# A change to a kernel

A Trainium2 kernel in raw Bass. Each change is traced through the code before it is run; then its result is given, and at the end why.

## The inputs

From the reference program:

~~~python
D_MODEL = 1024
BATCH = 1
SEQ = 256
DEPTH = 2
CHUNK = 64
N_MIXERS = 2
N_SSD_LAYERS = (DEPTH + 1) // 2
N_ATTN_LAYERS = DEPTH // 2
EPS = 1e-6
SSD_EXPAND = 2
SSD_D_INNER = SSD_EXPAND * D_MODEL
SSD_HEAD_DIM = 64
SSD_HEADS = SSD_D_INNER // SSD_HEAD_DIM
SSD_GROUPS = 4
SSD_HEADS_PER_GROUP = SSD_HEADS // SSD_GROUPS
SSD_STATE = 128
SSD_CONV = 4
SSD_CONV_CH = SSD_D_INNER + 2 * SSD_GROUPS * SSD_STATE
SSD_IN = SSD_D_INNER + SSD_CONV_CH + SSD_HEADS
ATTN_HEADS = 8
ATTN_HEAD_DIM = D_MODEL // ATTN_HEADS // 2
ATTN_V_DIM = 2 * ATTN_HEAD_DIM
ATTN_IN = 3 * D_MODEL
ROPE_THETA = 500000.0
ROPE_DIM = ATTN_HEAD_DIM // 4
Q_BLOCK = 128
D_FF = 2816
FFN_CONV = 3
N_A = DEPTH // 2
N_B = DEPTH - N_A
MEM_LEN = 256
MEM_HEADS = 4
MEM_HEAD_DIM = D_MODEL // 8
MEM_WIDTH = MEM_HEADS * MEM_HEAD_DIM
CONV_DIM = D_MODEL
CONV_WIDTH = 3
FOX_HEADS = 8
FOX_HEAD_DIM = D_MODEL // FOX_HEADS
FOX_WIDTH = FOX_HEADS * FOX_HEAD_DIM
D_FF_2 = ((8 * D_MODEL // 3 + 255) // 256) * 256
def setup_inputs(seed=0):
    out = dict(first_inputs(seed))
    for name, value in second_inputs(seed + 1).items():
        if name != "x":
            out[name + "_2"] = value
    return out
def setup_inputs(seed=0):
    import zlib
    import numpy as np
    out = dict(_drawn_inputs(seed))
    spreads = {}
    factors = {'ssd_conv_b': 2.775,
     'attn_q_norm_g': 2.885,
     'attn_k_norm_g': 2.957,
     'attn_lk1': 3.189,
     'attn_lk2': 5.004,
     'attn_subln_g': 3.048,
     'ffn_conv_b': 3.653,
     'ffn_norm_2': 4.304,
     'mix_norm_2': 2.909,
     'mem_norm_2': 8.0,
     'kv_norm_2': 8.0,
     'final_norm_2': 2.731}
    for name, (base, spread) in spreads.items():
        noise = np.random.default_rng([zlib.crc32(name.encode()), seed]).standard_normal(out[name].shape)
        drawn = base * np.exp(spread * noise) if base else spread * noise
        out[name] = __import__('jax').numpy.asarray(drawn.astype(out[name].dtype))
    for name, factor in factors.items():
        out[name] = (out[name] * factor).astype(out[name].dtype)
    return out
~~~

## The kernel

This version passes the check below. Parts that the changes do not touch are left out, as marked.

~~~python
import math
from contextlib import ExitStack, contextmanager
import numpy as np
import concourse.bass as bass
from concourse import mybir
F32 = mybir.dt.float32
F32R = mybir.dt.float32r
I32 = mybir.dt.int32
ACT = mybir.ActivationFunctionType
ALU = mybir.AluOpType
AX_X = mybir.AxisListType.X
P = 128
T = 256
TH = T // P
D = 1024
DK = D // P
EPS = 1e-6
RING = 3
SSD_ORDER = [("xbc", j) for j in (8, 9, 10, 11, 0, 1)] + [("z", 0), ("xbc", 2), ("xbc", 3), ("z", 1), ("xbc", 4), ("xbc", 5),
             ("z", 2), ("xbc", 6), ("xbc", 7), ("z", 3)]
GATE_PARTS = (6, 7, 7, 7, 5)
# ... lines 22 to 27 left out
KV_PARTS = (4, 3) * 8
# ... lines 29 to 32 left out
JOINT_UPS = (3, 3, 2, 2, 2, 2, 2, 2, 2, 2, 2)
# ... lines 34 to 37 left out
SSD_INNER, SSD_GROUPS, SSD_STATE, SSD_HEADS, SSD_HD, SSD_TAPS = 2048, 4, 128, 32, 64, 4
# ... lines 39 to 43 left out
SSD_XBC = SSD_INNER + 2 * SSD_GROUPS * SSD_STATE
FF = 2816
FT = FF // P
FU = FT // 2
ATT_HEADS, ATT_HD = 8, 64
# ... lines 49 to 55 left out
VALUE_COLUMNS = (10, 12, 14)
# ... lines 57 to 59 left out
        self.sem, self.n, self.step, self.loop, self.per = sem, start, step, None, 0
    def value(self, ahead=0):
        v = (self.n + ahead) * self.step
        return v if self.loop is None else v + self.loop * (self.per * self.step)
    def plus(self):
        self.n += 1
        return self.step
    def next(self, n=1):
        self.n += n
        return self.value()
# ... lines 70 to 74 left out
        self.eng, self.sem, self.all = eng, sem, {}
# ... lines 76 to 146 left out
def build_program(nc, A, out):
    with ExitStack() as ctx:
# ... lines 149 to 155 left out
        raw = sb("raw_weights", [P, RING, 2048])
        w_hi = sb("weights_hi", [P, RING, 2048], F32R)
        w_lo = sb("weights_lo", [P, RING, 2048], F32R)
# ... lines 159 to 162 left out
        h_hi, h_lo = h[:, :, 0, :], h[:, :, 1, :]
# ... lines 164 to 186 left out
        S = sb("scratch", [P, 7168])
# ... lines 188 to 196 left out
        ps = ctx.enter_context(nc.psum_tensor("ps", [P, 8, 512], F32))
# ... lines 198 to 229 left out
        v_last = proj[:, 8:16, :].rearrange("p (a k) t -> p a (k t)", a=TH)
# ... lines 231 to 256 left out
        def bank(b, n=2):
# ... lines 258 to 267 left out
        def vcol(name, i):
            return vec[:, bass.ds(COL[name] + i, 1)]
# ... lines 270 to 466 left out
        def _(pe):
# ... lines 468 to 531 left out
            def up_unit(first=False, ks=range(DK), b=None, reused=True, split=True, by_token=False, freed=None):
# ... lines 533 to 541 left out
                for k in ks:
                    if first:
                        pe.wait_ge(h_ready.sem, h_ready.next())
                    for a in range(2):
                        o = ps[:, 4 + s if b is None else b, a * T:(a + 1) * T]
                        if by_token:
# ... lines 548 to 551 left out
                            last = mm(o, h_lo[:, k, tok], wh[:, k, :], start=False, stop=(k == DK - 1),
                                      skip_group_check=True)
# ... lines 554 to 563 left out
            def wide_unit(b, first=False, ks=range(DK), reused=False):
                s = slot[0]
                if ks[0] == 0:
                    pe.wait_ge(lo_split.sem, lo_split.next())
                    if reused:
                        pe.wait_ge(evacuated.sem, evacuated.value(-1))
                    evacuated.n += 1
                wh = w_hi[:, s, :].rearrange("p (k n) -> p k n", k=DK)
                wl = w_lo[:, s, :].rearrange("p (k n) -> p k n", k=DK)
                for k in ks:
                    if first:
                        pe.wait_ge(h_ready.sem, h_ready.next())
                    for a in range(2):
                        mm(ps[:, b + a, :], wh[:, k, a * P:(a + 1) * P], h[:, k, :, :].rearrange("p c t -> p (c t)"),
                           start=(k == 0), stop=False, skip_group_check=True)
                        last = mm(ps[:, b + a, 0:T], wl[:, k, a * P:(a + 1) * P], h_hi[:, k, :],
                                  start=False, stop=(k == DK - 1), skip_group_check=True)
                if ks[-1] == DK - 1:
                    last.then_inc(su_done.sem, su_done.plus())
                    slot[0] = (s + 1) % RING
# ... lines 584 to 588 left out
            def down_unit(first=False, last=False, ms=range(DK), begin=True, end=True):
                s = slot[0]
                if begin:
                    pe.wait_ge(lo_split.sem, lo_split.next())
# ... lines 593 to 595 left out
                for m in ms:
                    o = ps[:, m // 2, (m % 2) * T:(m % 2 + 1) * T]
                    for k in range(2):
                        hi, lo = wh[:, k, m * P:(m + 1) * P], wl[:, k, m * P:(m + 1) * P]
                        mm(o, hi, act_hi[:, s, k, :], start=(first and k == 0 and m % 2 == 0), stop=False,
                           skip_group_check=True)
# ... lines 602 to 629 left out
            def ups(n):
                up_unit(first=True)
                second_up()
                more_ups(n - 2)
            def downs(n):
                down_unit(first=True)
                trips = (n - 2) // RING if n >= 2 + 2 * RING else 0
                if trips:
                    with c.repeat(trips, {lo_split: RING, hid_ready: RING, su_done: RING}):
                        for _ in range(RING):
                            down_unit()
# ... lines 641 to 648 stand in the diff
                    wide_unit(6, ks=range(DK // 2, DK))
# ... lines 650 to 656 stand in the diff
                if before_last_bank:
                    down_unit(first=True, ms=range(DK - 2), end=False)
                    before_last_bank()
                    down_unit(first=True, ms=range(DK - 2, DK), begin=False)
                else:
                    down_unit(first=True)
                with c.repeat(FU - 4, {lo_split: 3, evacuated: 2, su_done: 3, hid_ready: 1}):
                    wide_unit(4, reused=True)
                    wide_unit(6, reused=True)
                    down_unit()
                for _ in range(2):
                    wide_unit(4, reused=True)
                    wide_unit(6, reused=True)
                down_unit()
                down_unit()
                down_unit(last=True)
# ... lines 673 to 703 left out
            def small_product(n):
# ... lines 705 to 710 left out
                last.then_inc(small_done.sem, small_done.plus())
# ... lines 712 to 741 left out
            def state_out(g, b):
                pe.wait_ge(state_ready.sem, state_ready.next())
# ... lines 744 to 758 stand in the diff
                        mm(o[:, P:T], x_tok[g % 2][1][:, h, :], m[:, P:T], start=False, stop=True,
                           skip_group_check=True)
                        last = mm(o[:, 0:P], x_tok[g % 2][0][:, h, :], m[:, 0:P], start=False, stop=True,
                                  skip_group_check=True)
                    last.then_inc(y_done.sem, y_done.plus())
                def parts(t, halfway=lambda: None):
                    if t < len(GATE_PARTS):
                        part = sum(GATE_PARTS[:t])
                        for k in range(part, part + GATE_PARTS[t]):
                            if k == part + GATE_PARTS[t] // 2:
# ... lines 769 to 790 left out
                    last.then_inc(group_sum.sem, group_sum.plus())
                for t in range(SSD_STEPS):
# ... lines 793 to 798 stand in the diff
                        pe.wait_ge(in_ready.sem, in_ready.next(2))
                        turn_x(g + 1, 0, 6)
# ... lines 801 to 888 left out
            pe.wait_ge(half_split.sem, half_split.next())
            up_unit(first=True, ks=range(DK // 2), split=False)
            pe.wait_ge(lo_split.sem, lo_split.next())
            up_unit(first=True, ks=range(DK // 2, DK))
# ... lines 893 to 904 stand in the diff
            small_product(SSD_HEADS)
            more_ups(2)
            turn_small(SSD_HEADS, total=ssd_small_sum)
            up_unit()
# ... lines 909 to 954 left out
            def diff_step(t):
                part = sum(KV_PARTS[:t])
# ... lines 957 to 973 left out
            ffn()
# ... lines 975 to 982 left out
                down_unit(last=(j == 3))
# ... lines 984 to 992 stand in the diff
                mm(ps[0:8, b, 0:P], log_f[:, 0, :], upper[:], start=True, stop=True)
# ... lines 994 to 997 left out
                mm(ps[:, b, T + 8:T + 16], upper[:], log_f[:, 1, :], start=False,
# ... lines 999 to 1005 stand in the diff
            pe.wait_ge(evacuated.sem, evacuated.value(-1))
            def query_parts(t):
                part = sum(JOINT_UPS[:t])
                for k in range(part, part + JOINT_UPS[t]):
                    up_unit(ks=range(k % DK, k % DK + 1), b=JOINT_UP_BANKS[3 + k // DK])
# ... lines 1011 to 1037 left out
        def _(act):
# ... lines 1039 to 1060 left out
            h_hi_made = c("h_hi_made")
            half_made = c("half_made")
            half_sin = c("half_sin")
            hi_split = c("hi_split")
            hidden_ready = c("hidden_ready")
            in_ready = c("in_ready")
            small_done = c("small_done")
# ... lines 1068 to 1124 left out
            def split(s):
                act.wait_ge(landed[s].sem, landed[s].next())
                f(w_hi[:, s, :], raw[:, s, :], ACT.Copy).then_inc(hi_split.sem, hi_split.plus())
            def split_next(trips=1):
                if unit[0] + RING < UNITS:
                    split(slot[0])
                unit[0] += trips
                slot[0] = (slot[0] + 1) % RING
# ... lines 1133 to 1141 left out
            def units(n, work=lambda j, s: None, j0=0, late=lambda j, s: None, **extra):
                trips = n // RING if n >= 2 * RING else 0
                if trips:
                    with c.repeat(trips, per_trip(**{k: RING * v for k, v in extra.items()})) as i:
                        for j in range(RING):
                            act.wait_ge(su_done.sem, su_done.next())
                            s = slot[0]
                            work(i * RING + (j0 + j), s)
                            split_next(trips)
                            late(i * RING + (j0 + j), s)
                for j in range(j0 + trips * RING, j0 + n):
                    one_unit(work, j, late)
# ... lines 1154 to 1166 left out
            def skip(j, s):
                act.wait_ge(evacuated.sem, evacuated.next())
            def logs_and_exps():
                nc.scalar.preload_act_table_set("natural_log_exp_and_others")
            def inverse_root(dst, src, scale):
                f(dst, src, ACT.Ln, bias=eps_col, scale=scale).then_inc(step.sem, step.plus())
# ... lines 1173 to 1177 left out
            def copy_low(w, b):
                f(f_in[:, w, :, :], low_part(b), ACT.Copy).then_inc(low_copied.sem, low_copied.plus())
            def norm(gain, g0, again=False, h=True, stats=True, renew=True, src=x, sq=squares, ahead=False,
                     wide=True, columns=None):
                for b in range(4):
                    if not again:
                        act.wait_ge(x_ready.sem, x_ready.next())
                    for k in (2 * b, 2 * b + 1):
                        if h:
                            f(h_hi[:, k, :], src[:, k, :], ACT.Copy,
                              scale=vcol(gain, g0 + k)).then_inc(h_hi_made.sem, h_hi_made.plus())
                if stats:
                    f(sq, src[:], ACT.Square).then_inc(squares_made.sem, squares_made.plus())
                if renew is True:
                    split_next()
                elif renew:
                    renew()
                if ahead:
                    act.wait_ge(su_done.sem, su_done.next())
                    if wide:
                        copy_low(0, 4)
                    split_next()
                if stats:
                    logs_and_exps()
                    act.wait_ge(stat_done.sem, stat_done.next())
                    inverse_root(rstd[:], ps[:, FFN_STAT if ahead else STAT, 0:T], 1.0 / D).then_inc(rstd_ready.sem, rstd_ready.plus())
                    if columns:
                        root_columns(columns)
            def feed(src, j, s):
                f(act_hi[:, s, :, :], src[:, 2 * j:2 * j + 2, :],
                  ACT.Copy).then_inc(act_hi_made.sem, act_hi_made.plus())
            def downs(n, src, order=None, ready=lambda j: None, fed=0, split_ahead=False):
# ... lines 1210 to 1215 left out
                for j in range(n - 1):
                    act.wait_ge(su_done.sem, su_done.next())
                    if split_ahead:
                        split_next()
                    if j + RING < n:
# ... lines 1221 to 1227 stand in the diff
                        last = f(f_out[:, w, a, :], f_in[:, w, a, :], ACT.Identity,
                                 scale=vcol("ffn_conv_w", conv * 6 * FT + 4 * FT + a + tile),
                                 bias=vcol("ffn_conv_b", conv * 2 * FT + a + tile))
                    last.then_inc(conv_base.sem, conv_base.plus())
                wide = conv is None
                def gate(j, b=4, renewed=False):
                    if not renewed:
                        act.wait_ge(su_done.sem, su_done.next())
                        if wide:
                            copy_low(0, b)
                    act.wait_ge(evacuated.sem, evacuated.next())
                    if conv is None:
                        f(f_out[:, 0, :, :], f_in[:, 0, :, :], ACT.Silu).then_inc(gate_act.sem, gate_act.plus())
                    else:
                        tap_and_bias(0, j * 2)
                    if not renewed:
                        split_next()
# ... lines 1245 to 1255 left out
                def give(s):
                    act.wait_ge(hidden_ready.sem, hidden_ready.next())
                    f(act_hi[:, s, :, :], hidden, ACT.Copy).then_inc(act_hi_made.sem, act_hi_made.plus())
                extra = dict(evacuated=2, gate_act=1, hidden_ready=1, act_hi_made=1)
                if wide:
                    extra.update(low_copied=2)
                if conv is not None:
                    extra.update(conv_base=2, gate_ready=1)
                def trip(j, s, b=4):
                    gate(j, b)
                    up(j)
# ... lines 1267 to 1276 stand in the diff
                unit[0] = u0 + 3 * (FU - 5)
                trip(FU - 3, first)
                for j in (FU - 2, FU - 1):
                    gate(j)
# ... lines 1281 to 1285 left out
            def softmax_attention(kinds, between=lambda n: None):
# ... lines 1287 to 1303 left out
                def copy_turned(n):
# ... lines 1305 to 1307 left out
                    f(probs_t[n % 2][:, 0:nk], ps[:, turned_bank(kind), 0:nk],
                      ACT.Copy).then_inc(probs_copied.sem, probs_copied.plus())
                def copy_out(n):
                    kind, h, _ = steps[n]
                    act.wait_ge(out_done.sem, out_done.next())
                    f(proj[:, attention(kind)[2] + h, :], ps[:, 7, 0:T], ACT.Copy).then_inc(out_read.sem, out_read.plus())
# ... lines 1314 to 1326 left out
            def softplus(sp=sp):
# ... lines 1328 to 1331 left out
                f(sp[2], sp[1], ACT.Exp, scale=-1.0).then_inc(sp_exp.sem, sp_exp.plus())
                act.wait_ge(sp_one.sem, sp_one.next())
                f(sp[4], sp[3], ACT.Ln).then_inc(sp_ln.sem, sp_ln.plus())
            def small_weights():
                act.wait_ge(small_landed.sem, small_landed.next())
                f(small_hi[:], small_raw[:], ACT.Copy).then_inc(small_hi_made.sem, small_hi_made.plus())
# ... lines 1338 to 1348 left out
            def conv_xbc(j, s):
# ... lines 1350 to 1354 left out
                for a in range(2):
                    last = f(o[:, a, :], conv_in[:, a, :], ACT.Identity,
                             scale=vcol("ssd_conv_w", j * 2 + (3 * SSD_XBC // P + a)),
                             bias=vcol("ssd_conv_b", j * 2 + a))
                last.then_inc(conv_base.sem, conv_base.plus())
            def silu_xbc(j, s):
# ... lines 1361 to 1369 stand in the diff
                    f(x[:, 2 * b:2 * b + 2, :], bank(b), ACT.Copy).then_inc(x_ready.sem, 1)
                act.wait_ge(x_ready.sem, x_ready.next())
                for k in (2 * b, 2 * b + 1):
                    f(h_hi[:, k, :], x[:, k, :], ACT.Copy,
                      scale=vcol("norm_mix_g", k)).then_inc(h_hi_made.sem, h_hi_made.plus())
# ... lines 1375 to 1377 left out
            split_half(0).then_inc(half_made.sem, half_made.plus())
            act.wait_ge(setup_read.sem, 1)
            take_input(0)
            take_input(1)
            act.wait_ge(landed[0].sem, landed[0].next())
# ... lines 1383 to 1389 stand in the diff
            act.wait_ge(stat_done.sem, stat_done.next())
            inverse_root(rstd[:], ps[:, STAT, 0:T], 1.0 / D).then_inc(rstd_ready.sem, rstd_ready.plus())
# ... lines 1392 to 1408 left out
            def take_x(g, a, b):
                act.wait_ge(turned.sem, TURNED_BEFORE_X + 2 * g + a + 1)
                f(flat(x_tok[g % 2][a]), ps[:, b, :], ACT.Copy).then_inc(x_taken.sem, x_taken.plus())
            def state_copy(g, b):
                act.wait_ge(state_done.sem, state_done.next())
                f(state[g % 2], ps[:, b, :], ACT.Copy).then_inc(state_ready.sem, state_ready.plus())
# ... lines 1415 to 1448 left out
            def group_root(g):
                rs = group_rs[g % 3]
                act.wait_ge(group_sum.sem, group_sum.next())
                f(rs, ps[:, 5, 0:T], ACT.Ln, bias=eps_col,
                  scale=1.0 / (SSD_INNER // SSD_GROUPS)).then_inc(step.sem, step.plus())
# ... lines 1454 to 1535 left out
            half_h_read = c("half_h_read")
            act.wait_ge(half_h_read.sem, half_h_read.next())
            for k in range(DK):
                if k == DK // 2:
                    act.wait_ge(su_done.sem, su_done.next())
                f(h_hi[:, k, :], mem_raw[:, k, :], ACT.Copy,
                  scale=vcol("mem_norm_2", k)).then_inc(h_hi_made.sem, h_hi_made.plus())
# ... lines 1543 to 1547 left out
            heads_out, out_slot = proj[:, 24:32, :], (slot[0] + 8) % RING
# ... lines 1549 to 1599 left out
            units(4, late=feed_convolved, evacuated=1)
            downs(4, gated_out, ready=convolved, fed=RING)
            norm("ffn_norm_2", DK, ahead=True)
            ffn()
            act.wait_ge(small_free.sem, small_free.next())
            w_small_f = A["w_kvf_2"].rearrange("(k p) n -> p k n", p=P)[:, :, 2 * D:]
            act.dma_start(small_raw[:, :, 0:FOX_HEADS], w_small_f).then_inc(sem("small_landed"), 16)
            norm("kv_norm_2", 0, columns=VALUE_COLUMNS[2])
# ... lines 1608 to 1618 stand in the diff
            one_unit(late=skip)
            act.wait_ge(keys_stored.sem, keys_stored.value())
# ... lines 1621 to 1623 left out
            one_unit(late=skip)
# ... lines 1625 to 1650 left out
            for b in range(2):
                f(out_tok[:, 1, 512 * b:512 * b + 512], ps[:, 2 * b + 1, :], ACT.Copy,
                  scale=cols[:, 9:10]).then_inc(second_ready.sem, second_ready.plus())
        @block.vector
        def _(dve):
            v = nc.vector
            tt, stt, ts = v.tensor_tensor, v.scalar_tensor_tensor, v.tensor_scalar
# ... lines 1658 to 1686 left out
            h_hi_made = c("h_hi_made")
            h_ready = c("h_ready")
            half_made = c("half_made")
            half_split = c("half_split")
            half_sin = c("half_sin")
            hi_split = c("hi_split")
# ... lines 1693 to 1697 left out
            lo_split = c("lo_split")
            low_copied = c("low_copied")
            log_f_ready = c("log_f_ready")
            mask_ready = c("mask_ready")
# ... lines 1702 to 1746 left out
            def f32(ap):
                return ap.bitcast(F32)
# ... lines 1749 to 1757 left out
            def split(s):
                dve.wait_ge(hi_split.sem, hi_split.next())
                tt(w_lo[:, s, :], raw[:, s, :], f32(w_hi[:, s, :]),
                   ALU.subtract).then_inc(lo_split.sem, lo_split.plus())
            def split_next(trips=1):
                if unit[0] + RING < UNITS:
                    split(slot[0])
                unit[0] += trips
                slot[0] = (slot[0] + 1) % RING
# ... lines 1767 to 1772 left out
            def units(n, work, j0=0, **extra):
                trips = n // RING if n >= 2 * RING else 0
                if trips:
                    with c.repeat(trips, per_trip(**{k: RING * m for k, m in extra.items()})) as i:
                        for j in range(RING):
                            dve.wait_ge(su_done.sem, su_done.next())
                            work(i * RING + (j0 + j), slot[0])
                            split_next(trips)
                for j in range(j0 + trips * RING, j0 + n):
                    one_unit(work, j)
# ... lines 1783 to 1798 left out
            def scale(w):
# ... lines 1800 to 1806 left out
            def by_token(dst, b, at):
                tt(dst, bank(b), each(cols[:, at:at + 2], T), ALU.mult).then_inc(evacuated.sem, evacuated.plus())
# ... lines 1809 to 1813 left out
            def residual(scale=1.0):
                def take(b):
                    dve.wait_ge(bank_summed.sem, bank_summed.next())
                    t = x[:, 2 * b:2 * b + 2, :]
                    stt(t, bank(b), scale, t, ALU.mult, ALU.add).then_inc(x_ready.sem, x_ready.plus())
# ... lines 1819 to 1825 left out
            def norm(gain, g0, take=None, stats=True, renew=True, src=x, sq=squares, total=partial,
                     ahead=False, wide=True):
                for b in range(5):
                    if take and b < 4:
                        take(b)
                    for k in (2 * b - 2, 2 * b - 1):
                        if gain and k >= 0:
                            dve.wait_ge(h_hi_made.sem, h_hi_made.next())
                            stt(h_lo[:, k, :], src[:, k, :], vcol(gain, g0 + k), f32(h_hi[:, k, :]),
                                ALU.mult, ALU.subtract).then_inc(h_ready.sem, h_ready.plus())
                if take and renew is True:
                    split_next()
                if stats:
                    dve.wait_ge(squares_made.sem, squares_made.next())
                    add_chunks(sq, total)
                if renew is True:
                    split_next()
                elif renew:
                    renew()
                if ahead:
                    dve.wait_ge(su_done.sem, su_done.next())
                    if wide:
                        merge(0, 4)
                    split_next()
                if stats:
                    dve.wait_ge(rstd_ready.sem, rstd_ready.next())
            def feed(src, j, s):
                dve.wait_ge(act_hi_made.sem, act_hi_made.next())
                tt(act_lo[:, s, :, :], src[:, 2 * j:2 * j + 2, :], f32(act_hi[:, s, :, :]),
                   ALU.subtract).then_inc(hid_ready.sem, hid_ready.plus())
            def downs(n, src, order=None, prepare=lambda j: None, behind=False, fed=0, split_ahead=False):
# ... lines 1857 to 1864 left out
                for j in range(n - 1):
                    dve.wait_ge(su_done.sem, su_done.next())
                    if split_ahead and j < n - 2:
                        split_next()
                    if j + RING < n:
# ... lines 1870 to 1876 stand in the diff
                    for d in (1, 2):
                        for a in range(2):
# ... lines 1879 to 1881 left out
                            ins = stt(o, f_in[:, w, a, 0:T - d],
                                      vcol("ffn_conv_w", conv * 6 * FT + (2 - d) * 2 * FT + a + tile), o,
# ... lines 1884 to 1887 left out
                wide = conv is None
# ... lines 1889 to 1897 left out
                def gate(j, b=4, renewed=False):
                    taken(0, b, renewed)
                    if conv is not None:
                        taps(0, j * 2).then_inc(gate_ready.sem, gate_ready.plus())
                    if not renewed:
                        split_next()
# ... lines 1904 to 1915 left out
                def give(s):
                    dve.wait_ge(act_hi_made.sem, act_hi_made.next())
                    tt(act_lo[:, s, :, :], hidden, f32(act_hi[:, s, :, :]),
                       ALU.subtract).then_inc(hid_ready.sem, hid_ready.plus())
                extra = dict(evacuated=2, gate_act=1, hidden_ready=1, act_hi_made=1, hid_ready=1)
                if conv is None:
# ... lines 1922 to 1924 left out
                def trip(j, s, banks, between=lambda: None):
                    gate(j, banks[0])
                    between()
                    up(j, banks[1])
                    dve.wait_ge(su_done.sem, su_done.next())
# ... lines 1930 to 1939 stand in the diff
                    trip(i * 2 + 3, (first + 1) % RING, odd)
                unit[0] = u0 + 6 * twice
                trip(FU - 3, first, even)
                for j, banks in ((FU - 2, odd), (FU - 1, even)):
                    gate(j, banks[0])
                    up(j, banks[1])
# ... lines 1946 to 1953 left out
            def norm_small(n, total=small_sum):
                dve.wait_ge(small_done.sem, small_done.next())
# ... lines 1956 to 1987 left out
            def small_weights(n):
                dve.wait_ge(small_hi_made.sem, small_hi_made.next())
                tt(small_lo[:, :, 0:n], small_raw[:, :, 0:n], f32(small_hi[:, :, 0:n]),
                                         ALU.subtract).then_inc(small_ready.sem, small_ready.plus())
# ... lines 1992 to 2042 left out
            def first_low(k):
# ... lines 2044 to 2052 stand in the diff
                dve.wait_ge(turned.sem, turned.next())
                v.tensor_copy(x[:, 2 * b:2 * b + 2, :], bank(b)).then_inc(x_ready.sem, x_ready.plus())
            x_ready.n += 2
            dve.wait_ge(setup_read.sem, setup_read.value())
            dve.wait_ge(half_made.sem, half_made.next())
            split_half(0).then_inc(half_split.sem, half_split.plus())
            for k in range(DK // 2):
                first_low(k)
            dve.wait_ge(hi_split.sem, hi_split.next())
# ... lines 2062 to 2068 stand in the diff
            turned.n += 2
            dve.wait_ge(turned.sem, turned.next(2))
# ... lines 2071 to 2112 left out
            def decay_columns():
# ... lines 2114 to 2118 left out
                tt(dec, ps[:, STAT, 64:96], a_cs[:, 0:32], ALU.subtract).then_inc(decay_in.sem, decay_in.plus())
                dve.wait_ge(dt_logs.sem, dt_logs.next())
                tt(neg_acs, dt_log, a_cs, ALU.subtract).then_inc(step.sem, step.plus())
# ... lines 2122 to 2196 left out
            def gate(p):
                if p % 2 == 0:
                    dve.wait_ge(z_ready.sem, z_ready.next())
                dve.wait_ge(y_read.sem, y_read.value())
                t = proj[:, 16 + p, :]
                tt(t, t, proj[:, p, :], ALU.mult).then_inc(gated.sem, gated.plus())
# ... lines 2203 to 2270 left out
            stt(ang, turns, -TWO_PI_HI, ang, ALU.mult, ALU.add).then_inc(step.sem, step.plus())
            dve.wait_ge(step.sem, step.value())
            stt(ang, turns, -TWO_PI_LO, ang, ALU.mult, ALU.add).then_inc(step.sem, step.plus())
# ... lines 2274 to 2284 left out
            def finish_tables():
# ... lines 2286 to 2290 left out
                tt(lam_col, cols[:, 5:6], cols[:, 4:5], ALU.subtract).then_inc(step.sem, step.plus())
                dve.wait_ge(step.sem, step.value())
                ts(lam_col, lam_col, -LAMBDA_INIT, None, ALU.add).then_inc(step.sem, step.plus())
                ts(subln_col, vcol("attn_subln_g", 0), 1.0 - LAMBDA_INIT, None, ALU.mult).then_inc(step.sem, step.plus())
# ... lines 2295 to 2299 left out
            def rotate_pair(j, parts=range(3)):
                t = proj[:, 2 * j:2 * j + 2, :]
                if 0 in parts:
                    dve.wait_ge(qk_normed.sem, j + 1)
                    if j:
                        dve.wait_ge(qk_rotated.sem, qk_rotated.value())
                    tt(qk_a, t, rows(cos[:], 2), ALU.mult).then_inc(step.sem, step.plus())
                if 1 in parts:
                    dve.wait_ge(qk_swapped[j % 2].sem, qk_swapped[j % 2].next(4))
                    tt(qk_b, qk_swap[j % 2], rows(sin[:], 2), ALU.mult).then_inc(step.sem, step.plus())
                if 2 in parts:
                    dve.wait_ge(step.sem, step.value())
                    tt(t, qk_a, qk_b, ALU.add).then_inc(qk_rotated.sem, qk_rotated.plus())
            for n in range(3, 11):
# ... lines 2314 to 2316 left out
                else:
                    if n == 8:
                        dve.wait_ge(columns_ready.sem, columns_ready.next())
                    by_token(v_tok[:, :, T * (n - 8):T * (n - 7)], 4 + slot[0], VALUE_COLUMNS[0])
                if n == 3:
# ... lines 2322 to 2331 stand in the diff
                stt(h_lo[:, k, :], mem_raw[:, k, :], vcol("mem_norm_2", k), f32(h_hi[:, k, :]),
                    ALU.mult, ALU.subtract).then_inc(h_ready.sem, h_ready.plus())
            split_next()
            def to_memory(j, s):
# ... lines 2336 to 2339 left out
                else:
                    by_token(mem_v[:, l, :, T * (i - 2):T * (i - 1)], 5 - j % 2, VALUE_COLUMNS[1])
            heads_out, out_slot = proj[:, 24:32, :], (slot[0] + 8) % RING
            def norm_heads(i):
                dve.wait_ge(o_rstd.sem, o_rstd.next())
                o = proj[:, 24 + 2 * i:26 + 2 * i, :]
                stt(o, o, subln_col, o_rs[i], ALU.mult, ALU.mult).then_inc(source_ready.sem, source_ready.plus())
# ... lines 2347 to 2400 left out
            norm("ffn_norm_2", DK, residual(), ahead=True)
            ffn()
            norm("kv_norm_2", 0, residual(0.5))
# ... lines 2404 to 2413 stand in the diff
                dve.wait_ge(cum_f_done.sem, cum_f_done.next())
# ... lines 2415 to 2421 stand in the diff
            units(2, memory_queries, evacuated=1)
            mixed, out_slot = proj[:, 28:40, :], (slot[0] + 1) % RING
# ... lines 2424 to 2484 left out
~~~

## The check

Each version is built for the chip and then run in the instruction-level simulator with its race detector on. The run must end, and the outputs must be finite and agree with the reference within bounds. A version can fail by a data race, a semaphore race, a deadlock, NaN or inf, wrong values, a read of memory that it has not written, or a refusal by the build. The simulator fills memory that was never written with NaN and refuses most reads of bytes that still belong to an earlier tile. The race detector takes semaphore waits and drains, with what follows from them, as order. Queue order serves between TensorE's matmuls and transposes, except in the row-tile case below; on another engine it does not order a compute instruction's write after an earlier compute instruction's read, whatever the distance. It also counts as data races, when nothing orders them, two engines on one PSUM bank and 32-partition quadrant, reads included; two matmuls from different row tiles of one tiling mode into one bank and quadrant; and two Pool instructions in which different Q7 cores both read or both write the same 16 partitions, the cores being counted from each operand's start partition. A wait on an engine's compute instruction covers its earlier compute instructions. Most reads of SBUF or PSUM bytes last written under another tensor's name are refused, padding included.

## Change 1, to the kernel above

~~~diff
--- before.py
+++ after.py
@@ -641,8 +641,8 @@
                 for _ in range(n - 2 - RING * trips):
                     down_unit()
                 down_unit(last=True)
-            def ffn(stats=True, third=lambda: None, before_last_bank=None):
-                wide_unit(4, first=True)
+            def ffn(stats=True, third=lambda: None, before_last_bank=None, banks=(4, 0)):
+                wide_unit(banks[0], first=True)
                 if stats:
                     wide_unit(6, ks=range(DK // 2))
                     norm_sum(b=FFN_STAT)
@@ -650,7 +650,7 @@
                 else:
                     turn_small(FOX_HEADS, FFN_STAT)
                     wide_unit(6)
-                wide_unit(0)
+                wide_unit(banks[1])
                 third()
                 wide_unit(6, reused=True)
                 pe.wait_ge(evacuated.sem, evacuated.value(-1))
@@ -744,15 +744,17 @@
                 mm(ps[:, b, :], proj[:, 36 + g, P:T], state[g % 2], start=True,
                    stop=True).then_inc(state_read.sem, state_read.plus())
             def ssd_pairs():
-                def heads_out(p):
+                def turn_y_off(p):
                     g = p // 4
-                    pe.wait_ge(mask_ready.sem, mask_ready.next())
                     if p % 4 == 0:
                         pe.wait_ge(y_off_ready.sem, y_off_ready.next())
                     if y_read.due():
                         pe.wait_ge(y_read.sem, y_read.value())
                     mm(ps[:, y_bank(p), P:T], y_off[g % 2][:, p % 4 * P:p % 4 * P + P], ident[:],
-                       start=True, stop=False, skip_group_check=True)
+                       start=True, stop=False, is_transpose=True, skip_group_check=True)
+                def heads_out(p):
+                    g = p // 4
+                    pe.wait_ge(mask_ready.sem, mask_ready.next())
                     for q in range(2):
                         h, m = (2 * p + q) % 8, seg[p % 4][:, q, :]
                         o = ps[64 * q:64 * q + 64, y_bank(p), :]
@@ -793,6 +795,8 @@
                     g = t // 2
                     if t == 0:
                         pe.wait_ge(evacuated.sem, evacuated.value(-1))
+                    turn_y_off(2 * t)
+                    turn_y_off(2 * t + 1)
                     heads_out(2 * t)
                     heads_out(2 * t + 1)
                     if t % 2 == 0 and g + 1 < SSD_GROUPS:
@@ -893,12 +897,14 @@
             pe.wait_ge(pool_made.sem, pool_made.next(POOL_MADE))
             pe.wait_ge(first_staged.sem, first_staged.next(LOADED_FIRST - 1))
             turn_tiles(2, [vrows[:, 0:P]])
-            up_unit(ks=range(DK // 2), reused=False)
+            pe.wait_ge(half_split.sem, half_split.next())
+            up_unit(ks=range(DK // 2), split=False)
             norm_sum()
             pe.wait_ge(staged.sem, staged.next(LOADED_LATER))
             turn_tiles(0, [vrows[:, b * P:(b + 1) * P] for b in range(1, VBLOCKS)])
             mm(ps[:, 1, 0:1], freq_row, ones[0:1, 0:1], start=True,
                stop=True).then_inc(freq_done.sem, freq_done.plus())
+            pe.wait_ge(lo_split.sem, lo_split.next())
             up_unit(ks=range(DK // 2, DK))
             more_ups(2)
             pe.wait_ge(setup_read.sem, setup_read.next(2))
@@ -984,9 +990,11 @@
             ffn()
             up_unit(first=True)
             second_up(columns=True)
-            for n in range(2, 8):
+            for n in range(2, 7):
                 up_unit(by_token=(n >= 4))
             small_product(FOX_HEADS)
+            up_unit(by_token=True, ks=range(DK // 2), freed=c("half_h_read"))
+            up_unit(by_token=True, ks=range(DK // 2, DK))
             def gate_sums():
                 b = FFN_STAT
                 pe.wait_ge(log_f_ready.sem, log_f_ready.next())
@@ -999,7 +1007,7 @@
                    stop=True).then_inc(cum_f_done.sem, cum_f_done.plus())
             def gate_sums_read():
                 pe.wait_ge(cum_f_read.sem, cum_f_read.next())
-            ffn(stats=False, third=gate_sums, before_last_bank=gate_sums_read)
+            ffn(stats=False, third=gate_sums, before_last_bank=gate_sums_read, banks=(0, 4))
             up_unit(first=True, b=JOINT_UP_BANKS[0], reused=False)
             second_up(b=JOINT_UP_BANKS[1])
             up_unit(b=JOINT_UP_BANKS[2], reused=False)
@@ -1221,7 +1229,7 @@
                         give(j + RING)
                     if not split_ahead:
                         split_next()
-            def ffn(conv=None, ahead=True):
+            def ffn(conv=None, ahead=True, banks=(4, 0)):
                 def tap_and_bias(w, tile):
                     columns()
                     for a in range(2):
@@ -1267,10 +1275,10 @@
                     act.wait_ge(su_done.sem, su_done.next())
                     give(s)
                     split_next()
-                gate(0, renewed=ahead)
+                gate(0, banks[0], renewed=ahead)
                 up(0)
                 give((first + 1) % RING)
-                trip(1, (first + 1) % RING, 0)
+                trip(1, (first + 1) % RING, banks[1])
                 u0 = unit[0]
                 with c.repeat(FU - 5, per_trip(**extra)) as i:
                     trip(i + 2, (first + 1) % RING)
@@ -1361,9 +1369,9 @@
                 o = last_conv_out if j == LATE_XBC[-1] else conv_out
                 act.wait_ge(conv_done.sem, conv_done.next())
                 f(proj[:, bass.ds(j * 2 + 16, 2), :], o, ACT.Silu).then_inc(in_ready.sem, in_ready.plus())
-            def split_half(part):
+            def split_half(part, s=0):
                 half = slice(1024 * part, 1024 * part + 1024)
-                return f(w_hi[:, 0, half], raw[:, 0, half], ACT.Copy)
+                return f(w_hi[:, s, half], raw[:, s, half], ACT.Copy)
             def take_input(b):
                 if b >= 2:
                     act.wait_ge(turned.sem, b + 2)
@@ -1383,7 +1391,9 @@
             split_half(1).then_inc(hi_split.sem, hi_split.plus())
             take_input(2)
             take_input(3)
-            split(1)
+            act.wait_ge(landed[1].sem, landed[1].next())
+            split_half(0, 1).then_inc(half_made.sem, half_made.plus())
+            split_half(1, 1).then_inc(hi_split.sem, hi_split.plus())
             f(squares, x[:], ACT.Square).then_inc(squares_made.sem, squares_made.plus())
             split(2)
             small_weights()
@@ -1608,11 +1618,17 @@
             act.wait_ge(small_landed.sem, small_landed.next())
             f(small_hi[:, :, 0:FOX_HEADS], small_raw[:, :, 0:FOX_HEADS],
               ACT.Copy).then_inc(small_hi_made.sem, small_hi_made.plus())
-            units(8, late=skip, evacuated=1)
-            act.wait_ge(small_done.sem, small_done.next(2))
-            norm("ffn_norm_2", 2 * DK, again=True, stats=False, renew=None)
+            units(7, late=skip, evacuated=1)
+            act.wait_ge(half_h_read.sem, half_h_read.next())
+            for k in range(DK):
+                if k == DK // 2:
+                    act.wait_ge(su_done.sem, su_done.next())
+                f(h_hi[:, k, :], x[:, k, :], ACT.Copy,
+                  scale=vcol("ffn_norm_2", 2 * DK + k)).then_inc(h_hi_made.sem, h_hi_made.plus())
+            split_next()
+            skip(7, 0)
             softplus()
-            ffn(ahead=False)
+            ffn(ahead=False, banks=(0, 4))
             norm("mix_norm_2", DK)
             act.wait_ge(cum_f_read.sem, cum_f_read.next())
             act.dma_start(key_store, neg_cum[0:FOX_HEADS, :]).then_inc(keys_stored.sem, keys_stored.plus())
@@ -1870,7 +1886,7 @@
                         give(j + RING)
                     if not split_ahead and j < n - 2:
                         split_next()
-            def ffn(conv=None, ahead=True, third=lambda: None):
+            def ffn(conv=None, ahead=True, third=lambda: None, banks=(4, 0)):
                 first = (slot[0] - ahead) % RING
                 def taps(w, tile):
                     dve.wait_ge(conv_base.sem, conv_base.next())
@@ -1930,10 +1946,10 @@
                     give(s)
                     split_next()
                 even, odd = ((4, 6), (4, 6)) if wide else ((4, 5), (6, 7))
-                gate(0, renewed=ahead)
+                gate(0, banks[0], renewed=ahead)
                 up(0, even[1])
                 give((first + 1) % RING)
-                trip(1, (first + 1) % RING, (0, 6) if wide else odd, third)
+                trip(1, (first + 1) % RING, (banks[1], 6) if wide else odd, third)
                 u0, twice = unit[0], (FU - 5) // 2
                 with c.repeat(twice, {t: 2 * n for t, n in per_trip(**extra).items()}) as i:
                     trip(i * 2 + 2, (first + 1) % RING, even)
@@ -2044,9 +2060,9 @@
                 dve.wait_ge(h_hi_made.sem, h_hi_made.next())
                 stt(h_lo[:, k, :], x[:, k, :], vcol("norm_mix_g", k), f32(h_hi[:, k, :]),
                     ALU.mult, ALU.subtract).then_inc(h_ready.sem, h_ready.plus())
-            def split_half(part):
+            def split_half(part, s=0):
                 half = slice(1024 * part, 1024 * part + 1024)
-                return tt(w_lo[:, 0, half], raw[:, 0, half], f32(w_hi[:, 0, half]), ALU.subtract)
+                return tt(w_lo[:, s, half], raw[:, s, half], f32(w_hi[:, s, half]), ALU.subtract)
             dve.wait_ge(turned.sem, turned.next())
             v.tensor_copy(vec[:, 0:FIRST_GAINS], ps[:, 4, 0:FIRST_GAINS]).then_inc(setup_read.sem, setup_read.plus())
             for b in range(2):
@@ -2062,7 +2078,10 @@
             split_half(1).then_inc(lo_split.sem, lo_split.plus())
             for k in range(DK // 2, DK):
                 first_low(k)
-            split(1)
+            dve.wait_ge(half_made.sem, half_made.next())
+            split_half(0, 1).then_inc(half_split.sem, half_split.plus())
+            dve.wait_ge(hi_split.sem, hi_split.next())
+            split_half(1, 1).then_inc(lo_split.sem, lo_split.plus())
             dve.wait_ge(squares_made.sem, squares_made.next())
             add_chunks(squares, partial)
             split(2)
@@ -2322,10 +2341,11 @@
                     finish_tables()
                 norm_pair(n - 3)
                 split_next()
-                if n >= 4:
+                if 4 <= n < 10:
                     rotate_pair(n - 4)
             for k in range(DK):
                 if k == DK // 2:
+                    rotate_pair(6)
                     dve.wait_ge(su_done.sem, su_done.next())
                     by_token(v_tok[:, :, T * 3:T * 4], 4 + slot[0], VALUE_COLUMNS[0])
                 dve.wait_ge(h_hi_made.sem, h_hi_made.next())
@@ -2404,10 +2424,17 @@
             small_weights(FOX_HEADS)
             units(4, to_proj(0), evacuated=1)
             dve.wait_ge(columns_ready.sem, columns_ready.next())
-            for j in range(4):
+            for j in range(3):
                 one_unit(lambda j, s: by_token(v_last[:, :, T * j:T * (j + 1)], 4 + s, VALUE_COLUMNS[2]), j)
             norm_small(FOX_HEADS)
-            norm("ffn_norm_2", 2 * DK, stats=False, renew=None)
+            for k in range(DK):
+                if k == DK // 2:
+                    dve.wait_ge(su_done.sem, su_done.next())
+                    by_token(v_last[:, :, T * 3:T * 4], 4 + slot[0], VALUE_COLUMNS[2])
+                dve.wait_ge(h_hi_made.sem, h_hi_made.next())
+                stt(h_lo[:, k, :], x[:, k, :], vcol("ffn_norm_2", 2 * DK + k), f32(h_hi[:, k, :]),
+                    ALU.mult, ALU.subtract).then_inc(h_ready.sem, h_ready.plus())
+            split_next()
             softplus(True, gate_bias, FOX_HEADS, FFN_STAT)
             ts(log_f, sp[7][:, :, 0:FOX_HEADS], -1.0, None, ALU.mult).then_inc(log_f_ready.sem, log_f_ready.plus())
             def read_gate_sums():
@@ -2415,7 +2442,7 @@
                 v.tensor_copy(cum_f, ps[:, FFN_STAT, T:T + 16].rearrange("p (a h) -> p a h", a=TH))
                 ts(neg_cum[0:FOX_HEADS, :], ps[0:FOX_HEADS, FFN_STAT, 0:T], -1.0, None,
                    ALU.mult).then_inc(cum_f_read.sem, cum_f_read.plus())
-            ffn(ahead=False, third=read_gate_sums)
+            ffn(ahead=False, third=read_gate_sums, banks=(0, 4))
             norm("mix_norm_2", DK, residual(0.5))
             memory_queries = queries_to_proj(24, JOINT_UP_BANKS)
             last_queries = queries_to_proj(16, JOINT_UP_BANKS[2:])
~~~

### Trace

1. Hunks in order.
- PE `ffn`: gains `banks`. The first and third wide units take their PSUM bank pair from it.
- `ssd_pairs`: the y_off product moves out of `heads_out` into `turn_y_off`, with `is_transpose=True`. Both of a step's turns now come before both heads.
- PE start: the second unit waits `half_split`, with `split=False`, and `lo_split` only before its second half; `reused=False` is gone.
- PE before the last FFN but one: by-token unit 7 comes after `small_product`, in two halves, with `freed=c("half_h_read")`; the FFN takes banks (0, 4).
- ACT: `ffn` banks; `split_half(part, s)`; slot 1 in halves; `units(7)` plus a hand-written h loop; the `small_done.next(2)` wait is removed.
- DVE: `ffn` banks; slot 1 in halves; `rotate_pair(6)` moved into the memory h loop; three by-token units plus a hand-written loop.

2. `wide_unit` order in the last FFN but one: W1 in banks 0,1; W2 in 6,7; W3 in 4,5; W4 in 6,7 (reused). Let the evacuated count be B before W1. W4 waits B+3-1 = B+2, so W2 has left banks 6,7. After W4, `evacuated.value(-1)` is B+3: W1 has left 0,1 before `down_unit(first=True)` writes bank 0. The loop's first `wide_unit(4, reused=True)` waits B+3, which is W3, the user of 4,5. The next `wide_unit(6)` waits B+4, which is W4. The permutation holds in the first trip, and later trips are unchanged.

3. Do the readers agree? ACT has `gate(0, banks[0], ...)` and `trip(1, ..., banks[1])`; DVE has `gate(0, banks[0], ...)` and `(banks[1], 6)`. All three blocks pass (0, 4). The other FFNs keep (4, 0), and the `ahead` path of the wide ones copies from 4. The banks match in each call.

4. Could W1 hit data in bank 0 or 1 that is still to be read? The residual sums there were read by the DVE in `norm("kv_norm_2", 0, residual(0.5))`, long before the new h_ready increments that W1 waits for. `small_product`'s bank is in left-out lines, but `norm_small` reads it on the DVE before the h loop, so the h_ready waits cover that read as well. `gate_sums` writes FFN_STAT; `before_last_bank` guards only m = 6, 7, bank 3, so FFN_STAT is kept apart from banks 0 and 1.

5. Is unit 7's bank (4+s) read before W2 or W3 writes it? The DVE does `by_token(v_last[:, :, T * 3:T * 4], 4 + slot[0], ...)` at k = 4, before the increments for k = 4..7. W1 waits all eight, and W2 and W3 follow it on PE. W1 itself may start after k = 0, but it writes 0,1 only. That is closed by the k = 4 placement.

6. h overwritten too early? ACT waits `half_h_read.next()` before h_hi[0..3]. PE increments it after the first half of unit 7, and `small_product`, which reads all of h, is already ahead of it. Matmuls complete in program order, as the Trainium skill's TensorE page says. Chunks 4..7 wait su_done of unit 7. DVE h_lo writes follow h_hi_made and inherit both orders. The removed `small_done` wait protected the same reads and has a later replacement. The body of `freed` is left out; the name's earlier ACT use has the same shape, and this use would wait for value 2.

7. Counts: ACT `units(7)` is 2 trips of 3 plus one, then one su_done wait, one `split_next()` and `skip(7, 0)`. That makes 8 su_done, 8 splits, 8 evacuated. DVE: 4 + 3 + 1 of each. PE: units 0, 1, then n = 2..6, then unit 7: eight. DVE `norm_small` waits small_done, which PE issues before unit 7 without needing unit 7 evacuated; unit 7 waits only for five evacuations, units 0..4. No cycle.

8. Slot 1 at the start. ACT half_made goes 1 then 2, hi_split 1 then 2. DVE waits half_made 2, increments half_split to 2, waits hi_split 2, increments lo_split to 2. PE waits half_split 2, multiplies k = 0..3, runs `norm_sum`, then waits lo_split 2. The DVE adds the chunks after its second half, so `norm_sum` is reachable. Raw slot 1 is waited on through `landed[1]`. h is complete because unit 0 consumed all h_ready.

9. Does the default `reused=True` hang? By the form in `wide_unit`, the wait would be n-1 = 0 with one unit issued: satisfied at once. `up_unit`'s own lines are left out; unit 0 already runs with `split=False` and default `reused`.

10. `rotate_pair(6)` at k = 4 needs qk_normed 7, produced by the `norm_pair` calls finished by then, and its swap in buffer 0. It still precedes its su_done wait. Can anything wait for it before h_hi 0..3? Pair 7 uses swap buffer 1, freed by pair 5. ACT's left-out lines could matter, but none printed waits on pair 6. Inside, qk_a is guarded by qk_rotated and the add by step.

11. y_off turns. Step t: turns 2t and 2t+1, then heads 2t and 2t+1. `start=True` clears the bits of each pair's bank, and only that bank. Would both share one bank? `y_bank(p)` is left out; a function of p with a `due()` allowance suggests alternation. With two banks, pair 2t+1 waits for the read of 2t-1, whose heads belong to step t-1: t = 0 has none outstanding, t = 7 waits for pair 13. No printed line makes that read need heads 2t. The t = 0 evacuated wait still precedes the turns.

12. Does accumulation onto a transpose work? Columns P:T then receive `start=False` sums from the masks. The Trainium skill's PSUM page says an fp32 transpose did set its bits, unlike 2-byte ones. Output is F32 `ps`; y_off's dtype is in left-out lines, yet a plain product into F32 with the same `ident` is consistent with fp32. The transpose also equals the former y_off.T times identity. Columns 0:P have clear bits and are overwritten first by the q = 0 and q = 1 heads, in separate 64-partition halves. The values stay the same.

13. Mask and y_off waits swap order; both semaphores have the same number of waits. An earlier y_off read only frees its buffer sooner.

14. Weighing: no printed line gives a failure. The riskiest new access is the h_hi[0..3] rewrite during unit 7, closed by `act.wait_ge(half_h_read.sem, half_h_read.next())` after `small_product`. Remaining doubt lies in accumulation over the fp32 transpose and the unseen `y_bank`/`due`. The forecast is a pass.

Verdict before the run: it passes the check (chance of passing: 77 in 100).

### Result

The version passed the check. It also gave the right result on a Trainium2 chip.

## Why change 1 passed

A near version failed with a data race:

~~~text
PsumBankConflict: PSUM bank conflict (core 0): DVE READ(ps) and the earlier PE WRITE(ps) both use PSUM bank 5, partitions 0-31, and nothing orders them: the earlier instruction is PE instruction #9876 and engine DVE is only synchronized with PE instructions through #9860.
Prior Instruction I-8785 :  PE Matmult out=[dt.float32@ps_set+2560:[[4096, 128], [1, 256]]] in=[dt.float32r@normed_set+1536:[[4096, 128], [1, 256]], dt.float32r@weights_lo_set+4992:[[6144, 128], [1, 128]]] start_tensor_calc=False stop_tensor_calc=False tile_size=(128, 128) tile_position=(0, 0) 
[cut]
~~~

From that version to this one (the hunks that bear on the fault; 6 others are left out):

~~~diff
--- before.py
+++ after.py
@@ -642,6 +642,6 @@
                     down_unit()
                 down_unit(last=True)
-            def ffn(stats=True, third=lambda: None, before_last_bank=None):
-                wide_unit(4, first=True)
+            def ffn(stats=True, third=lambda: None, before_last_bank=None, banks=(4, 0)):
+                wide_unit(banks[0], first=True)
                 if stats:
                     wide_unit(6, ks=range(DK // 2))
@@ -651,5 +651,5 @@
                     turn_small(FOX_HEADS, FFN_STAT)
                     wide_unit(6)
-                wide_unit(0)
+                wide_unit(banks[1])
                 third()
                 wide_unit(6, reused=True)
@@ -1008,5 +1008,5 @@
             def gate_sums_read():
                 pe.wait_ge(cum_f_read.sem, cum_f_read.next())
-            ffn(stats=False, third=gate_sums, before_last_bank=gate_sums_read)
+            ffn(stats=False, third=gate_sums, before_last_bank=gate_sums_read, banks=(0, 4))
             up_unit(first=True, b=JOINT_UP_BANKS[0], reused=False)
             second_up(b=JOINT_UP_BANKS[1])
~~~

The place most easily broken is PSUM bank 5 at the start of the last FFN but one. Unit 7's by-token result sits in bank `4 + slot[0]`, and the DVE reads it only at `k == DK // 2`. By then it has raised `h_ready` for k = 0..3, which is all `wide_unit(banks[0], first=True)` needs for its first four k steps.

In the near version that unit was `wide_unit(4, first=True)`, writing banks 4 and 5. The message's prior matmul fits it. Output offset 2560 is 5 * 512, bank 5. `normed_set+1536` is k = 3. `weights_lo_set+4992` is 2 * 2048 + 3 * 256 + 128, so slot 2, k = 3, a = 1. Unit 7 then held slot 1, so its result was in bank 5. The DVE read is likely `by_token(v_last[:, :, T * 3:T * 4], ...)`; the message does not name it.

Here `banks=(0, 4)` puts the first unit in banks 0 and 1. Banks 4 and 5 are written by the third unit, after the first has waited for all eight `h_ready`. The increments for k = 4..7 follow the DVE's read. The deciding rule, that two engines on one bank and quadrant need an order, is in the message and on the Trainium skill's PSUM page.

The trace in hindsight. The forecast was right. Step 5 decided it: the first unit "writes 0,1 only", and the read at k = 4 precedes the last four increments. Step 14 named the `h_hi` rewrite as the riskiest access, while the near run failed at the bank that step 5 had closed. Step 11 guessed at `y_bank` and `due`, step 12 at the dtype of `y_off`, step 9 at the body of `up_unit`, step 6 at that of `freed`, and steps 4 and 10 leaned on left-out lines. The passing run and the right result on the chip settle the doubts about accumulating onto the transpose and about `y_bank` for this program.

To carry over. When the next stage's inputs are released chunk by chunk before an old PSUM result is read, check which bank the first matmuls write after the earliest increments. By these increments, a read placed between two of them is ordered only before the matmuls that wait for the later one and those that follow such a wait on PE.
